# A change to a kernel

A Trainium2 kernel in raw Bass. Each change is traced through the code before it is run; then its result is given, and at the end why.

## The inputs

From the reference program:

~~~python
D_MODEL = 1024
BATCH = 1
SEQ = 256
DEPTH = 2
GRID_W = 64
CTX_LEN = 256
HEAD_DIM = 64
NORM_EPS = 1e-6
POOL_WIDTH = D_MODEL // 4
POOL_WINDOWS = (2, 4, 8, 16)
POOL_GROUP = POOL_WIDTH // 4
GLA_WIDTH = D_MODEL // 4
GLA_DK = 64
GLA_DV = 64
GLA_HEADS = GLA_WIDTH // GLA_DV
GLA_GATE_RANK = 16
GLA_GATE_NORM = 16.0
GLA_CHUNK = 64
ATTN_WIDTH = D_MODEL // 2
ATTN_Q_HEADS = ATTN_WIDTH // HEAD_DIM
ATTN_KV_HEADS = ATTN_Q_HEADS // 4
ATTN_KV_WIDTH = ATTN_KV_HEADS * HEAD_DIM
Q_BLOCK = 128
ROPE_THETA = 10000.0
MLP_HIDDEN = 4 * D_MODEL
IN_SIZES = (POOL_WIDTH,
            GLA_HEADS * GLA_DK, GLA_HEADS * GLA_DK,
            GLA_WIDTH, GLA_WIDTH,
            GLA_GATE_RANK, GLA_GATE_RANK,
            ATTN_WIDTH, ATTN_KV_WIDTH, ATTN_KV_WIDTH)
IN_WIDTH = sum(IN_SIZES)
MIX_WIDTH = POOL_WIDTH + GLA_WIDTH + ATTN_WIDTH
N_MIXERS = 2
RMS_EPS = 1e-6
L2_EPS = 1e-6
GDN_HEADS = 8
GDN_DK = 128
GDN_DV = 128
GDN_CONV = 4
GDN_CHUNK = 64
N_DIL_GROUPS = 3
def setup_inputs(seed=0):
    out = dict(first_inputs(seed))
    for name, value in second_inputs(seed + 1).items():
        if name != "x":
            out[name + "_2"] = value
    return out
def setup_inputs(seed=0):
    import zlib
    import numpy as np
    out = dict(_drawn_inputs(seed))
    spreads = {}
    factors = {'g_mix': 2.881,
     'b_gate': 7.24,
     'g_gla': 7.588,
     'g_q': 8.0,
     'g_k': 8.0,
     'norm_mix_2': 4.828,
     'norm_ffn_2': 5.134,
     'gdn_norm_w_2': 8.0,
     'dil_q_norm_2': 23.267,
     'dil_k_norm_2': 21.939}
    for name, (base, spread) in spreads.items():
        noise = np.random.default_rng([zlib.crc32(name.encode()), seed]).standard_normal(out[name].shape)
        drawn = base * np.exp(spread * noise) if base else spread * noise
        out[name] = __import__('jax').numpy.asarray(drawn.astype(out[name].dtype))
    for name, factor in factors.items():
        out[name] = (out[name] * factor).astype(out[name].dtype)
    return out
~~~

## The kernel

This version passes the check below. Parts that the changes do not touch are left out, as marked.

~~~python
from contextlib import ExitStack
import numpy as np
import concourse.bass as bass
from concourse import mybir
F32 = mybir.dt.float32
F32R = mybir.dt.float32r
U8 = mybir.dt.uint8
ALU = mybir.AluOpType
ACT = mybir.ActivationFunctionType
AX = mybir.AxisListType
D = 1024
UW = 2080
# ... lines 13 to 28 left out
class Made:
    def __init__(self, ins):
        self.ins = ins
    def then_inc(self, signal, *keys):
        by = signal.up(keys)
        if self.ins is not None:
            self.ins.then_inc(signal.sem, by)
class Engine:
# ... lines 37 to 40 left out
    def wait_ge(self, signal, key):
        if self.eng is None:
            return
        v = signal.at[key]
        if self.held.get(signal, 0) < v:
            self.held[signal] = v
            self.eng.wait_ge(signal.sem, v)
    def matmul(self, o, l, r, start, stop):
        return Made(None if self.eng is None else self.eng.matmul(o, l, r, start=start, stop=stop))
# ... lines 50 to 53 left out
    def transpose(self, o, i, idn):
        return Made(None if self.eng is None else self.eng.transpose(o, i, idn))
    def act(self, o, i, f, **k):
        return Made(None if self.eng is None else self.eng.activation(o, i, f, **k))
    def copy(self, o, i):
        return Made(None if self.eng is None else self.eng.tensor_copy(o, i))
    def tt(self, o, a, b, op):
        return Made(None if self.eng is None else self.eng.tensor_tensor(o, a, b, op))
    def ts(self, o, a, s1, s2, op0, op1=None):
        if self.eng is None:
            return Made(None)
        if s2 is None:
            return Made(self.eng.tensor_scalar(o, a, s1, None, op0))
        return Made(self.eng.tensor_scalar(o, a, s1, s2, op0, op1))
    def stt(self, o, a, s, b, op0, op1):
        return Made(None if self.eng is None else self.eng.scalar_tensor_tensor(o, a, s, b, op0, op1))
    def reduce(self, o, i, op, **k):
        return Made(None if self.eng is None else self.eng.tensor_reduce(o, i, AX.X, op, **k))
    def reciprocal(self, o, i):
        return Made(None if self.eng is None else self.eng.reciprocal(o, i))
# ... lines 74 to 79 left out
class Ring:
    def __init__(self, *banks):
        self.set(*banks)
    def set(self, *banks):
        self.banks, self.n = banks, 0
    def next(self):
        self.n += 1
        return self.banks[(self.n - 1) % len(self.banks)]
class Banks:
    def __init__(self, aps):
        self.aps, self.bank, self.before, self.had = aps, {}, {}, {}
    def take(self, key, ring):
        b = ring.next()
        self.bank[key], self.before[key] = b, self.had.get(b)
        self.had[b] = key
        return self.aps[b]
    def of(self, key):
        return self.aps[self.bank[key]]
class Tile:
    def __init__(self, i, j, name, idx, k0, nk, c0, n):
        self.i, self.j, self.name, self.idx, self.k0, self.nk, self.c0, self.n = i, j, name, idx, k0, nk, c0, n
    def of(self, ap):
        return ap[:, 0:self.nk * self.n].rearrange("p (k n) -> p k n", k=self.nk)
# ... lines 103 to 109 left out
def run(*streams):
    for g in streams:
        for _ in g:
            pass
# ... lines 114 to 119 left out
def program(nc, T, out):
    ctx = ExitStack()
    with ctx:
# ... lines 123 to 129 left out
        AR = sb("AR", 15360)
# ... lines 131 to 136 left out
        X2 = alias("X2", 2048, F32, th0 + 4 * 2048), alias("X3", 2048, F32, th0 + 4 * 6144)
# ... lines 138 to 145 left out
        XR = sb("XR", 4096)
# ... lines 147 to 153 left out
        banks = Banks([ctx.enter_context(nc.psum_tensor(f"ps{i}", [128, 512], F32))[:, :] for i in range(8)])
        gring, ring, oring, aring, lring, pring = [Ring(0) for _ in range(6)]
# ... lines 156 to 159 left out
        IDN, TRIF, TRIB, SSUF, SPRE, ONE16, MSKT, MSKN = [cf(i) for i in range(8)]
# ... lines 161 to 163 left out
        def small(n):
            a = at[0]
            at[0] += n
            assert at[0] <= 1744
            return SM[:, a:a + n]
        NH = small(32)
        VC = small(68)
        BMC = small(96)
        CWC = small(96)
        MODC = small(192).rearrange("p (l s j k) -> p l s j k", l=2, s=2, j=6)
        GS = small(64).rearrange("p (l s j k) -> p l s j k", l=2, s=2, j=2)
        GQK = small(256).rearrange("p (l a d) -> p l a d", l=2, a=2)
        GGLA = small(128).rearrange("p (l d) -> p l d", l=2)
        GNW = small(128)
        DQK = small(128).rearrange("p (a d) -> p a d", a=2)
        ALD = small(16)
        WP = small(256).rearrange("p (l a d) -> p l a d", l=2, a=2)
        ecol = small(8)
        s_pj = [small(8) for _ in range(4)]
        s_at = [small(24) for _ in range(2)]
        s_tn = [small(2) for _ in range(4)]
        s_xg = [small(2) for _ in range(2)]
        s_gl = [small(8) for _ in range(2)]
# ... lines 187 to 193 stand in the diff
        SC2 = CF[:, 1536:1792].rearrange("p (k s) -> p k s", k=8)
        SEL = CF[:, 1792:1794]
        CROW = AR[0:2, 0:1024]
        signals = []
        def signal(name, by=1):
            s = Signal(ctx.enter_context(nc.semaphore(name)), by)
            signals.append(s)
            return s
        ld_c, ld_id, ld_x, ld_ctx, ld_small, ld_wg, ld_cf, ld_mu, ld_gf, ld_row, ld_di, ld_lm, ld_xr, st_out = [
            signal(n, 16) for n in ("ld_c", "ld_id", "ld_x", "ld_ctx", "ld_small", "ld_wg", "ld_cf", "ld_mu",
                                    "ld_gf", "ld_row", "ld_di", "ld_lm", "ld_xr", "st_out")]
        w_land = [signal(f"w_land{i}", 16) for i in range(NRAW)]
        act_c, dve_c, pe_c, pool_c = [signal(n) for n in ("act_const", "dve_const", "pe_const", "pool_const")]
        act_w, dve_w = signal("w_hi"), signal("w_lo")
        pe_gemm = signal("gemm")
# ... lines 209 to 215 stand in the diff
        act_hd, pool_hd, dve_hd = [signal(n) for n in ("hid_act", "hid_pool", "hid_dve")]
        act_gd, dve_gd, pe_gd, pool_gd = [signal(n) for n in ("gdn_act", "gdn_dve", "gdn_pe", "gdn_pool")]
        act_iv, dve_iv, pe_iv, pool_iv = [signal(n) for n in ("inv_act", "inv_dve", "inv_pe", "inv_pool")]
        act_op, dve_op, pe_op, pool_op = [signal(n) for n in ("opd_act", "opd_dve", "opd_pe", "opd_pool")]
        pe, act, dve, pool, sp = [Engine() for _ in range(5)]
        def wait_free(key):
            had = banks.before.get(key)
            if had is None or pe.eng is None:
                return
            for s in signals:
                if ("free", had) in s.at:
                    pe.wait_ge(s, ("free", had))
                    return
            raise KeyError(had)
        tiles, split_tiles, tile_of = [], [], {}
        turns = [0]
        def use(name, idx, k0, nk, c0, n, split=True, own=None):
            key = (name, idx, k0, c0)
# ... lines 234 to 275 left out
        def act_splits(now):
            while due(act.j, now):
                t = split_tiles[act.j]
                had = held(t)
                for h, a, b in halves_of(t):
# ... lines 281 to 283 left out
                    act.act(t.hi[:, a:b], t.raw[:, a:b], ACT.Copy).then_inc(act_w, ("hi", t.i, h))
# ... lines 285 to 297 left out
        def pe_rows(key, ws, tls, lhs, need, r=gring, apart=False):
            n, nk = ws[0][5], sum(w[3] for w in ws)
            for (c, w), ti in row_steps(ws, tls, apart):
# ... lines 301 to 306 left out
                for k in range(t.nk):
                    kk = t.k0 - ws[0][2] + k
                    pe.wait_ge(dve_w, ("lo", t.i, 2 * k // t.nk))
# ... lines 310 to 312 left out
                said = [("used", t.i)] if ti == tls[-1] else []
                if c == len(ws) - 1:
                    said.append(("acc", key, ti))
                if said:
                    m.then_inc(pe_gemm, *said)
                yield
        def act_rows(key, ws, tls, evac=None, apart=False):
# ... lines 320 to 325 left out
        def dve_rows(key, ws, tls, evac=None, apart=False):
# ... lines 327 to 332 left out
        def pool_rows(key, ws, tls, evac=None):
# ... lines 334 to 356 left out
        def act_modulate(m):
# ... lines 358 to 360 left out
            act.act(ROWS, banks.of(("mod", m)), ACT.Copy).then_inc(act_mod, ("free", ("mod", m)), ("row", m))
# ... lines 362 to 368 left out
        def dve_modturn(m):
# ... lines 370 to 372 left out
            dve.copy(MODC[:, l, :, ch // 2, 4 * (ch % 2):4 * (ch % 2) + 4], b[:, 0:8].rearrange("p (k s) -> p s k", s=2)).then_inc(
# ... lines 374 to 378 left out
        def dve_modend(l, c0, c1):
# ... lines 380 to 382 left out
            for sq in range(2):
                dve.tt(MODC[:, l, sq, js], MODC[:, l, sq, js], BMv[:, l, js], ALU.add).then_inc(dve_mod, ("bias", l, c1))
            dve.wait_ge(dve_mod, ("bias", l, c1))
            for j in range(2):
                if c0 <= 6 * j + 2 < c1:
                    for sq in range(2):
                        dve.stt(GS[:, l, sq, j, :], MODC[:, l, sq, 3 * j + 1, :], 1.0, VCv[:, j, l, :], ALU.add, ALU.mult).then_inc(
# ... lines 390 to 418 left out
        def act_square(t, ti, c, junk=None):
            said = ("sq", t, ti, c)
# ... lines 421 to 427 left out
            act.act(o, XRt[:, ti, 512 * c:512 * c + 512], ACT.Square, accum_out=s_tn[ti][:, c:c + 1]).then_inc(act_tn, said)
        def pool_rstd(t, ti):
            s = s_tn[ti]
            pool.wait_ge(act_tn, ("sq", t, ti, 1))
            pool.tt(s[:, 0:1], s[:, 0:1], s[:, 1:2], ALU.add).then_inc(pool_tn, ("sum", t, ti))
            pool.wait_ge(pool_tn, ("sum", t, ti))
            pool.ts(s[:, 0:1], s[:, 0:1], 1.0 / D, EPS, ALU.mult, ALU.add).then_inc(pool_tn, ("mean", t, ti))
            pool.wait_ge(pool_tn, ("mean", t, ti))
            pool.tt(s[:, 0:1], s[:, 0:1], NH[:, 0:1], ALU.pow).then_inc(pool_tn, ("rstd", t, ti))
        def dve_norm(t, ti, had=None, row=None):
# ... lines 438 to 443 left out
            if row is None:
                dve.ts(xb, XRt[:, ti, :], s, None, ALU.mult).then_inc(dve_tn, ("xn", t, ti))
            else:
                dve.stt(xb, XRt[:, ti, :], s, row, ALU.mult, ALU.mult).then_inc(dve_tn, ("xn", t, ti))
# ... lines 448 to 458 left out
        def act_turned(t, ti, modulated):
            hi, _, cs = block(t, ti)
            xb = XNb[ti % 2]
            for h in range(2):
# ... lines 463 to 465 left out
                if not modulated:
                    act.act(hi[:, ks, cs], h4(b), ACT.Copy).then_inc(act_tn, ("hi", t, ti, h))
                    continue
                g, sh, done = gain_of(t, ti)
                if h == 0:
                    act.wait_ge(dve_mod, done)
                    for i in range(4):
                        m = act.act(xb[:, 128 * i:128 * i + 128], b[:, 128 * i:128 * i + 128], ACT.Identity, scale=g[:, i:i + 1],
                                    bias=sh[:, i:i + 1])
# ... lines 475 to 478 left out
                act.act(hi[:, ks, cs], h4(xb[:, 512 * h:512 * h + 512]), ACT.Copy).then_inc(act_tn, ("hi", t, ti, h))
# ... lines 480 to 525 left out
        def sp_start():
            sp.dma(CROW[0:1, :], T["c_ctx"].rearrange("(a n) -> a n", a=1)).then_inc(ld_c, "c_ctx")
            sp.dma(CROW[1:2, :], T["c"]).then_inc(ld_c, "c")
            sp.dma(CF[:, 0:128], T["cf"][:, 0:128]).then_inc(ld_id, "idn")
        def pe_start():
            b = banks.take("crow", ring)
            pe.wait_ge(act_c, "silu")
            pe.wait_ge(ld_id, "idn")
# ... lines 534 to 547 left out
            pe.transpose(b[:, 256:352], CWR, IDN[0:96, 0:96]).then_inc(pe_c, "cols")
            for ti in range(4):
                pe_norm("in0", ti)
        def act_start():
# ... lines 552 to 567 left out
            act.dma(AR[:, 12544:13568], T["mu"]).then_inc(ld_mu, "mu")
# ... lines 569 to 571 left out
        def dve_start():
# ... lines 573 to 575 left out
            dve.wait_ge(ld_id, "idn")
            dve.reduce(SEL, IDN.rearrange("p (g c) -> p c g", g=4)[:, 0:2, :], ALU.add).then_inc(dve_c, "sel")
            dve.wait_ge(pe_c, "crow")
            dve.wait_ge(dve_c, "sc0")
            dve.copy(SC2[:, :, 0:2], banks.of("crow")[:, 0:16].rearrange("p (k s) -> p k s", k=8)).then_inc(dve_c, ("free", "crow"), "sc")
# ... lines 581 to 588 left out
            dve.copy(CWC, b[:, 256:352]).then_inc(dve_c, ("free", "cols"), "cols")
# ... lines 590 to 595 left out
            dve.copy(MU[:, :], AR[:, 12544:13568]).then_inc(dve_c, "mu")
# ... lines 597 to 687 left out
        def act_given(l, n, ti):
# ... lines 689 to 704 left out
            elif n == "pq":
                act.act(PU[ti], ps[:, 0:256], ACT.Copy).then_inc(act_pj, ("p", l, ti))
                act.act(st[:, 0:256], ps[:, 256:512], ACT.Copy).then_inc(act_pj, ("free", ((n, l), ti)), ("row", l, n, ti))
        def act_feature(l, n, ti):
# ... lines 709 to 715 left out
            if n == "akv":
                act.act(KT[:, cs], b[:, 0:128], ACT.Copy).then_inc(act_pj, free, ("kt", l, ti))
            elif n == "aq":
                act.act(QT[sq][:, :, ss], h4(b), ACT.Copy, scale=0.125).then_inc(act_pj, free, ("qt", l, ti))
            else:
                to, scale, what = (GQT, 0.125, "gq") if n == "pq" else (GKT, 1.0, "gk")
                act.act(to[sq][:, :, ss], b[:, 0:256].rearrange("p (a t) -> p a t", a=2), ACT.Copy, scale=scale).then_inc(
                    act_pj, free, (what, l, ti))
        def pool_project(p):
# ... lines 725 to 728 left out
            for s in range(len(steps) + LAG):
                if s < len(steps) and steps[s][1] == 1:
                    n, c, ti = steps[s]
                    if n in ("akv", "aq"):
# ... lines 733 to 735 left out
                        pool.ts(sv, sv, 1.0 / 64, EPS, ALU.mult, ALU.add).then_inc(pool_pj, ("mean", l, n, ti))
# ... lines 737 to 744 left out
        def dve_project(p):
            l = PASSES[p][0]
            steps = PSTEPS[p]
            for s in range(len(steps) + LAG):
# ... lines 749 to 757 left out
                if r := given(steps, s - LAG):
                    if r[0] == "gr":
                        b = banks.of(("f", l, "gr", r[2]))
                        dve.wait_ge(pe_pj, ("turn", l, "gr", r[2]))
                        dve.copy(RT[0:32, 128 * r[2]:128 * r[2] + 128], b[0:32, 0:128]).then_inc(
                            dve_pj, ("free", ("f", l, "gr", r[2])), ("rt", l, r[2]))
                yield
        def dve_given(l, n, ti):
            ps = banks.of(((n, l), ti))
            if n in ("akv", "aq"):
# ... lines 768 to 770 left out
                if n == "akv":
                    dve.copy(UA[:, ti, :], ps[:, 128:256]).then_inc(dve_pj, ("av", l, ti))
                dve.reduce(s[:, 0:nh], st[:, 0:64 * nh].rearrange("p (h d) -> p h d", h=nh), ALU.add).then_inc(dve_pj, ("sum", l, n, ti))
            elif n == "kv":
# ... lines 775 to 777 left out
                if ti < 2:
                    if ti in UPD[l]:
                        dve.copy(UK[:, ti, :], ps[:, 0:256])
                    else:
                        dve.copy(UK[:, ti, :], ps[:, 0:256]).then_inc(dve_pj, free, ("gv", l, ti))
                if ti in UPD[l]:
# ... lines 784 to 786 left out
                    dve.copy(st[:, 0:256], ps[:, 0:256]).then_inc(dve_pj, free, ("gv", l, ti), ("row", l, n, ti))
        def dve_qk(l, n, ti):
# ... lines 789 to 819 left out
            dve.tt(st[:, 0:w], st[:, 0:w], RTM[:, 0:w], ALU.add).then_inc(dve_pj, ("row", *k))
# ... lines 821 to 843 left out
        STEPS = [(qt, a) for qt in range(2) for a in range(4)]
# ... lines 845 to 863 left out
        def pe_attention(l, sq):
            nk = 2 + 2 * sq
            for step in range(len(STEPS) + TAIL):
                if step < len(STEPS):
                    qt, a = STEPS[step]
                    pe.wait_ge(act_pj, ("qt", l, 2 * sq + qt))
                    for tj in range(nk):
                        pe.wait_ge(act_pj, ("kt", l, tj))
                    for v in range(2):
                        p = slice(64 * v, 64 * v + 64)
                        b = att_take("s", l, sq, step, v)
                        if (sq, v) == (0, 1):
                            pe.wait_ge(pe_at, ("s", l, sq, step, 0))
                        pe.matmul(b, QT[sq][p, a, 128 * qt:128 * qt + 128], KT[p, 0:128 * nk], True, True).then_inc(pe_at, ("s", l, sq, step, v))
                u = step - 2
                if 0 <= u < len(STEPS):
                    qt, a = STEPS[u]
# ... lines 881 to 893 left out
                    m.then_inc(pe_at, ("o", l, sq, u))
# ... lines 895 to 914 left out
        def act_exp(l, sq, step, v):
            qt, a = STEPS[step]
# ... lines 917 to 955 left out
        def dve_attention(l, sq):
            for step in range(len(STEPS) + TAIL):
                if step < len(STEPS):
                    qt, a = STEPS[step]
                    mx = s_at[qt][:, 0:8].rearrange("p (v a) -> p v a", v=2)[:, :, a]
# ... lines 961 to 1096 left out
        def pe_gla(l, sq):
# ... lines 1098 to 1110 left out
            if g.full:
                for i in range(2):
                    b = key("cum", i)
                    pe.wait_ge(V, ("la", l, i))
                    for d, tri in enumerate((TRIF, TRIB)):
                        for a in range(2):
                            n0 = 256 * d + 128 * a
# ... lines 1118 to 1149 left out
            for li, s in enumerate(GSTEPS):
# ... lines 1151 to 1159 left out
                for i in range(2):
                    for a in range(2):
                        n0 = 256 * i + 128 * a
# ... lines 1163 to 1171 left out
            for d in range(2):
                for a in range(2):
                    n0 = 256 * d + 128 * a
# ... lines 1175 to 1189 left out
            for i, ti in enumerate(g.tl):
                for f, a in ((0, 0), (0, 1), (1, 0), (1, 1)):
                    h, o = 2 * a + f, bf[f][:, 128 * i + 64 * a:128 * i + 64 * a + 64]
                    p = slice(64 * f, 64 * f + 64)
                    n0 = 512 * f + 256 * i + 128 * a
# ... lines 1195 to 1214 left out
            def of(*k):
                return banks.of(("gla", l, sq, *k)), ("free", ("gla", l, sq, *k))
# ... lines 1217 to 1278 left out
            def of(*k):
                return banks.of(("gla", l, sq, *k)), ("free", ("gla", l, sq, *k))
# ... lines 1281 to 1713 left out
        def act_final():
            for c in range(2):
                for ti in TLS:
# ... lines 1717 to 1719 left out
                    act.act(XNb[ti % 2][:, 512 * c:512 * c + 512], XG[:, ti - 2, 512 * c:512 * c + 512], ACT.Square,
                            accum_out=s_xg[ti - 2][:, c:c + 1]).then_inc(act_tn, ("sq", "gdn", ti, c))
# ... lines 1722 to 1866 left out
        def act_conv(c):
            b = banks.of((("qkv", c), 0))
            act.wait_ge(pe_gemm, ("acc", ("qkv", c), 0))
            for f in range(2):
# ... lines 1871 to 1878 left out
                said = [("free", (("qkv", c), 0))] if f == 1 else []
# ... lines 1880 to 1926 left out
        def dve_l2(c0, scale):
# ... lines 1928 to 1931 left out
            dve.ts(r, banks.of(("l2s", c0))[:, 0:16], 16.0 * scale, EPS * scale, ALU.mult, ALU.add).then_inc(
# ... lines 1933 to 1948 left out
        def act_gates_of_rule():
            act.wait_ge(dve_gd, "ab")
            act.act(BE, BE, ACT.Exp, scale=-1.0).then_inc(act_gd, "be")
# ... lines 1952 to 1954 left out
            act.act(ALD[:, 0:8], ALD[:, 0:8], ACT.Exp).then_inc(act_gd, "ald")
            act.wait_ge(act_gd, "dg0")
            act.act(sv, sv, ACT.Exp, scale=-1.0).then_inc(act_gd, "dg1")
            act.wait_ge(act_gd, "dg1")
            act.act(sv, sv, ACT.Ln, bias=1.0).then_inc(act_gd, "dg2")
        def dve_gates_of_rule():
            sv = s_dg.rearrange("p (t h) -> p t h", t=2)
            dve.wait_ge(act_gd, "be")
            dve.ts(BE, BE, 1.0, None, ALU.add).then_inc(dve_gd, "be1")
            dve.wait_ge(dve_gd, "be1")
            dve.reciprocal(BE, BE).then_inc(dve_gd, "be")
            dve.wait_ge(act_gd, "dg2")
            dve.stt(Av, Av, 0.0, sv, ALU.max, ALU.add).then_inc(dve_gd, "sp")
# ... lines 1968 to 1971 left out
            dve.ts(Av, Av, -16.0, None, ALU.mult).then_inc(dve_gd, "g")
# ... lines 1973 to 2057 left out
        def act_inverses():
            for gi in range(4):
                act.wait_ge(dve_iv, ("ex", gi))
                act.act(EXb[gi], EXb[gi], ACT.Exp, scale=-1.0).then_inc(act_iv, ("ex", gi))
# ... lines 2062 to 2064 left out
            for li in range(1, 7):
                for gi in range(4):
# ... lines 2067 to 2069 left out
                    act.act(CP[gi], banks.of(("c", li, gi))[:, 0:256], ACT.Copy).then_inc(act_iv, ("free", ("c", li, gi)), ("c", li, gi))
# ... lines 2071 to 2074 left out
                for gi in range(4):
                    act.wait_ge(pe_iv, ("t", li, gi))
                    act.act(half(TB[gi], 0, li), half(banks.of(("t", li, gi)), 0, li), ACT.Copy).then_inc(
# ... lines 2078 to 2104 left out
        def dve_inverses():
# ... lines 2106 to 2119 left out
            for gi in range(4):
                dve.wait_ge(pool_iv if gi % 2 else dve_iv, ("mask", 0, gi))
                dve.tt(h4(TB[gi]), mid(IDN, 4), h4(EXb[gi]), ALU.subtract).then_inc(dve_iv, ("t", gi))
                dve.wait_ge(pe_iv, ("mt", gi))
                dve.tt(h4(TTb[gi]), mid(IDN, 4), h4(banks.of(("mt", gi))), ALU.subtract).then_inc(
# ... lines 2125 to 2168 left out
        def act_operands():
            for gi, (ch, hg) in enumerate(GROUPS):
                if ch == 1:
                    act.wait_ge(dve_op, ("ex", gi))
                    act.act(ERb[hg], banks.of(("osum", gi)), ACT.Exp).then_inc(act_op, ("free", ("osum", gi)), ("er", hg))
                ex = OEX[gi % 3]
                act.wait_ge(dve_op, ("ex", gi))
                act.act(ex, ex, ACT.Exp).then_inc(act_op, ("ex", gi))
# ... lines 2177 to 2407 left out
        def act_value(gi):
            act.wait_ge(pe_op, ("val", gi))
            act.act(VN[gi], banks.of(("val", gi)), ACT.Copy).then_inc(act_op, ("free", ("val", gi)), ("vn", gi))
# ... lines 2411 to 2413 left out
        def act_outturn(gi):
# ... lines 2415 to 2417 left out
            act.act(OH[:, 4 * hg:4 * hg + 4, 128 * ch:128 * ch + 128], h4(banks.of(("ot", gi))), ACT.Copy).then_inc(act_op, ("oh", gi))
        def act_chunks():
            act_value(0)
            for hg in range(2):
                act.wait_ge(pe_op, ("wt", hg))
                act.act(NB[2 + hg], banks.of(("wt", hg)), ACT.Copy, scale=-1.0).then_inc(act_op, ("free", ("wt", hg)), ("wt", hg))
            act.wait_ge(pe_op, ("s1", 0))
            act.act(S1[0], banks.of(("s1", 0)), ACT.Copy).then_inc(act_op, ("free", ("s1", 0)), ("s1", 0))
# ... lines 2426 to 2435 left out
        def dve_value(gi):
            dve.wait_ge(pe_op, ("val", gi))
            dve.copy(VN[gi], banks.of(("val", gi))).then_inc(dve_op, ("free", ("val", gi)), ("vn", gi))
        def dve_outsum(gi):
            dve.wait_ge(act_op, ("sq", gi))
            dve.reduce(s_go[gi], h4(VBb[gi]), ALU.add).then_inc(dve_op, ("osum", gi))
# ... lines 2442 to 2450 left out
        def dve_chunks():
            dve_value(1)
            dve.wait_ge(pe_op, ("s1", 1))
            dve.copy(S1[1], banks.of(("s1", 1))).then_inc(dve_op, ("free", ("s1", 1)), ("s1", 1))
# ... lines 2455 to 2468 left out
        def pool_chunks():
            for gi, (ch, hg) in enumerate(GROUPS):
                s = s_go[gi]
                pool.wait_ge(dve_op, ("osum", gi))
                pool.ts(s, s, 1.0 / 128, EPS, ALU.mult, ALU.add).then_inc(pool_op, ("mean", gi))
# ... lines 2474 to 2535 left out
        def act_ffn(l, t):
            def rounded(c):
                _, tb, hi, _ = ffn_parts(c)
                act.wait_ge(pool_hd, ("fm", l, c))
                act.act(hi, tb, ACT.Copy).then_inc(act_hd, ("fh", l, c))
# ... lines 2541 to 2556 left out
        def dve_ffn(l, t):
# ... lines 2558 to 2561 left out
            for c in range(11):
                for x, o in enumerate(ffn_parts(c)[0:2]):
# ... lines 2564 to 2567 left out
                        dve.wait_ge(*((pool_hd, ("fm", l, c - 4)) if x == 0 else (dve_hd, ("f", l, c - 4))))
                    for f in range(2):
                        dve_halves(dve_hd, o[:, 256 * f:256 * f + 256], ("f", l, c, x), f, ("sum", l, c, x, f))
            rest(10)
            dve_out(("fd", l), fd_spec(l), t)
# ... lines 2573 to 2581 stand in the diff
        DSTEPS += [("v", g, c, ti) for g in range(3) for c in range(2) for ti in TLS]
        def d_spec(kind, x):
            c0 = 1536 * DQKS[x][1] + 512 * DQKS[x][0] if kind == "qk" else 3072 + 512 * x
            return spec("dil_w_in_2", 0, 0, 8, c0, 512)
        def d_given(s):
            return DSTEPS[s] if 0 <= s < len(DSTEPS) and DSTEPS[s][2] == 1 else None
# ... lines 2588 to 2590 left out
        def pe_dproject():
            for s in range(len(DSTEPS) + LAG):
                if s < len(DSTEPS):
                    kind, x, c, ti = DSTEPS[s]
                    if c == 0 and ti == 2:
                        g = pe_rows(("d" + kind, x), d_spec(kind, x), TLS, rows_of("dil"), normed("dil"))
                    next(g)
                if (r := d_given(s - LAG)) and r[0] == "qk":
                    x, ti = r[1], r[3]
                    b = banks.take(("dt", x, ti), ring)
                    wait_free(("dt", x, ti))
                    pe.wait_ge(pool_pj, ("drow", x, ti))
                    n = nrm_of(x, ti)[0]
# ... lines 2604 to 2609 stand in the diff
                if s < len(DSTEPS):
                    kind, x, c, ti = DSTEPS[s]
                    if ti == 2:
                        w = d_spec(kind, x)[c]
                        act_splits(tile_of[w[0], w[1], w[2], w[4]])
                    if c == 1 and kind == "qk":
                        n, had, _ = nrm_of(x, ti)
                        act.wait_ge(pe_gemm, ("acc", ("dqk", x), ti))
                        if had:
                            act.wait_ge(pe_pj, ("dturn", *had))
                        act.act(n, banks.of((("dqk", x), ti)), ACT.Square).then_inc(act_pj, ("dsq", x, ti))
                    if c == 1 and kind == "v" and ti == 2:
                        act.wait_ge(pe_gemm, ("acc", ("dv", x), ti))
                        act.act(VD[:, 0, 512 * x:512 * x + 512], banks.of((("dv", x), ti)), ACT.Copy).then_inc(
                            act_pj, ("free", (("dv", x), ti)), ("dv", x))
                if (r := d_given(s - LAG)) and r[0] == "qk":
                    x, ti = r[1], r[3]
                    g, kind = DQKS[x]
                    act.wait_ge(pe_pj, ("dturn", x, ti))
# ... lines 2629 to 2634 stand in the diff
                if c == 1 and kind == "qk":
                    sv = nrm_of(x, ti)[2]
                    pool.wait_ge(dve_pj, ("dsum", x, ti))
                    pool.ts(sv, sv, 1.0 / 64, EPS, ALU.mult, ALU.add).then_inc(pool_pj, ("dmean", x, ti))
                    pool.wait_ge(pool_pj, ("dmean", x, ti))
                    pool.tt(sv, sv, NH[:, 0:8], ALU.pow).then_inc(pool_pj, ("drstd", x, ti))
                if (r := d_given(s - 1)) and r[0] == "qk":
                    x, ti = r[1], r[3]
# ... lines 2643 to 2648 stand in the diff
                kind, x, c, ti = DSTEPS[s]
                if ti == 2:
                    w = d_spec(kind, x)[c]
                    dve_splits(tile_of[w[0], w[1], w[2], w[4]])
                if c == 1 and kind == "qk":
                    n, _, sv = nrm_of(x, ti)
                    dve.wait_ge(act_pj, ("dsq", x, ti))
                    dve.reduce(sv, n.rearrange("p (h d) -> p h d", h=8), ALU.add).then_inc(dve_pj, ("dsum", x, ti))
                if c == 1 and kind == "v" and ti == 3:
                    dve.wait_ge(pe_gemm, ("acc", ("dv", x), ti))
                    dve.copy(VD[:, 1, 512 * x:512 * x + 512], banks.of((("dv", x), ti))).then_inc(dve_pj, ("free", (("dv", x), ti)), ("dv", x))
                if (r := d_given(s - 1)) and r[0] == "qk":
                    x, ti = r[1], r[3]
                    n, _, sv = nrm_of(x, ti)
# ... lines 2663 to 2776 stand in the diff
        def advance(g, n):
            for _ in range(n):
                next(g)
        def part(g, n):
            for _ in range(n):
                next(g, None)
# ... lines 2783 to 2829 left out
        def pe_program():
# ... lines 2831 to 2850 left out
            lring.set(6, 7)
            next(order)
            gring.set(0, 1, 2, 3)
            lring.set(4, 5)
            ring.set(6, 7)
            next(order)
            aring.set(0, 1, 2)
            lring.set(3, 4, 5)
            oring.set(6)
            ring.set(7)
            next(order)
            gring.set(0, 1, 2, 3)
            ring.set(4, 5, 6)
            run(order)
            pe_final()
            ring.set(5, 6, 7)
            oring.set(4)
            pe_gdn()
# ... lines 2869 to 2877 stand in the diff
        def act_program():
            act_start()
            run(common_order(act_project, act_attention, act_pooling, act_gla, act_mods, act_work, lambda sq, _: act_next(sq)))
# ... lines 2881 to 2888 stand in the diff
            dve_start()
            run(common_order(dve_project, dve_attention, dve_pooling, dve_gla, dve_mods, dve_work, lambda sq, _: dve_next(sq)))
# ... lines 2891 to 2898 stand in the diff
            pool_start()
            order = common_order(pool_project, nothing, nothing, pool_gla, nothing, pool_work, lambda sq, _: pool_next(sq))
            advance(order, 2)
            pool.wait_ge(pe_gl[0], ("turn", 0))
            pool.dma(XRt[:, 0:2, :], T["ctx"][0].rearrange("(t p) d -> p t d", p=128)).then_inc(ld_xr, ("rows", 0))
            next(order)
# ... lines 2905 to 2907 left out
            advance(order, 3)
            pool.wait_ge(pe_at, ("s", 1, 1, len(STEPS) - 1, 1))
            pool_row("gdn")
            next(order)
# ... lines 2912 to 2914 left out
            pool.wait_ge(pe_at, ("o", 1, 1, len(STEPS) - 1))
            pool.wait_ge(dve_pj, ("row", 1, "akv", 3))
            pool.dma(GF, T["g_final"].partition_broadcast(128)).then_inc(ld_gf, "gf")
            run(order)
            pool_final()
            pool_gdn()
            pool.wait_ge(dve_tn, ("xn", "ffn0", 3))
# ... lines 2922 to 2928 stand in the diff
            pool_ffn(1)
        def sp_program():
            sp_start()
            load_weights()
# ... lines 2933 to 2944 left out
        banks.had = {}
# ... lines 2946 to 2998 left out
    for g, (span, dil) in enumerate(((128, 1), (128, 4), (128, 16))):
# ... lines 3000 to 3023 left out
~~~

## The check

Each version is built for the chip and then run in the instruction-level simulator with its race detector on. The run must end, and the outputs must be finite and agree with the reference within bounds. A version can fail by a data race, a semaphore race, a deadlock, NaN or inf, wrong values, a read of memory that it has not written, or a refusal by the build. The simulator fills memory that was never written with NaN and refuses most reads of bytes that still belong to an earlier tile. The race detector takes semaphore waits and drains, with what follows from them, as order. Queue order serves between TensorE's matmuls and transposes, except in the row-tile case below; on another engine it does not order a compute instruction's write after an earlier compute instruction's read, whatever the distance. It also counts as data races, when nothing orders them, two engines on one PSUM bank and 32-partition quadrant, reads included; two matmuls from different row tiles of one tiling mode into one bank and quadrant; and two Pool instructions in which different Q7 cores both read or both write the same 16 partitions, the cores being counted from each operand's start partition. A wait on an engine's compute instruction covers its earlier compute instructions. Most reads of SBUF or PSUM bytes last written under another tensor's name are refused, padding included.

## Change 1, to the kernel above

~~~diff
--- before.py
+++ after.py
@@ -187,7 +187,7 @@
         s_l2 = [small(16) for _ in range(2)]
         s_dg = small(16)
         s_go = [small(4) for _ in range(4)]
-        s_da = [small(3) for _ in range(8)]
+        s_dau = small(24)
         RT = R8[:, 0:512]
         WG = R8[:, 512:1536].rearrange("p (l n) -> p l n", l=2)
         ROWS = CF[:, 1024:1536]
@@ -209,7 +209,7 @@
         act_mod, pe_mod, dve_mod = signal("mod_row"), signal("mod_turn"), signal("mod_col")
         act_tn, pool_tn, dve_tn, pe_tn = [signal(n) for n in ("norm_act", "norm_rstd", "norm_dve", "norm_turn")]
         act_pj, pool_pj, dve_pj, pe_pj = [signal(n) for n in ("feat_act", "feat_pool", "feat_dve", "feat_turn")]
-        pe_at, act_at, dve_at = [signal(n) for n in ("att_pe", "att_act", "att_dve")]
+        pe_at, act_at, dve_at, pool_at = [signal(n) for n in ("att_pe", "att_act", "att_dve", "att_pool")]
         pe_mx, act_mx, dve_mx = [signal(n) for n in ("mix_pe", "mix_act", "mix_dve")]
         pe_gl, act_gl, dve_gl, pool_gl = [[signal(f"{n}{q}") for q in range(2)] for n in ("gla_pe", "gla_act", "gla_dve", "gla_pool")]
         pe_ga, act_ga, dve_ga, dve_rs, pool_rs = [signal(n) for n in ("gate_pe", "gate_act", "gate_dve", "res_dve", "res_pool")]
@@ -2573,9 +2573,11 @@
         QTd, KTd = [AR[:, 3072 * i:3072 * i + 3072].rearrange("p (c t) -> p c t", c=12) for i in range(2)]
         VD = AR[:, 6144:9216].rearrange("p (t n) -> p t n", t=2)
         NRM = [AR[:, 9216 + 512 * i:9728 + 512 * i] for i in range(4)]
-        PBd = [AR[:, 11264 + 768 * i:12032 + 768 * i] for i in range(3)]
-        PTd = [XR[:, 768 * i:768 * i + 768] for i in range(2)]
-        LG = [X2[0][:, 768 * i:768 * i + 768] for i in range(2)]
+        LG = [[X2[i][:, 768 * v:768 * v + 768] for v in range(2)] for i in range(2)]
+        PBd = [[AR[:, 9216 + 1536 * i + 768 * v:9984 + 1536 * i + 768 * v] for v in range(2)] for i in range(3)]
+        PTd = [[x[:, 768 * v:768 * v + 768] for v in range(2)] for x in (XR[:, 0:1536], AR[:, 13824:15360])]
+        DG = [[XR[:, 1536 + 256 * i + 128 * v:1664 + 256 * i + 128 * v] for v in range(2)] for i in range(2)]
+        DSM = [(s[0:2], s[2:4], s[4:6]) for s in [[s_dau[:, 6 * i + j:6 * i + j + 1] for j in range(6)] for i in range(4)]]
         DI = PMD[:, 0:1536].rearrange("p (t g n) -> p t g n", t=2, g=3)
         DQKS = [(g, kind) for g in range(3) for kind in range(2)]
         DSTEPS = [("qk", x, c, ti) for x in range(6) for c in range(2) for ti in TLS]
@@ -2604,6 +2606,7 @@
                     for i in range(4):
                         m = pe.transpose(b[:, 128 * i:128 * i + 128], n[:, 128 * i:128 * i + 128], IDN)
                     m.then_inc(pe_pj, ("dturn", x, ti))
+                yield
         def act_dproject():
             act.wait_ge(pe_gemm, ("acc", (("fd", 0), 1), 3))
             for s in range(len(DSTEPS) + LAG):
@@ -2629,6 +2632,7 @@
                     dst = (KTd if kind else QTd)[:, 4 * g:4 * g + 4, 128 * ti - 256:128 * ti - 128]
                     act.act(dst, h4(banks.of(("dt", x, ti))), ACT.Copy, scale=1.0 if kind else 0.125).then_inc(
                         act_pj, ("free", ("dt", x, ti)), "dqk")
+                yield
         def pool_dproject():
             for s in range(len(DSTEPS)):
                 kind, x, c, ti = DSTEPS[s]
@@ -2643,6 +2647,7 @@
                     n3 = nrm_of(x, ti)[0].rearrange("p (h d) -> p h d", h=8)
                     pool.wait_ge(dve_pj, ("dnorm", x, ti))
                     pool.tt(n3, n3, mid(DQK[:, DQKS[x][1], :], 8), ALU.mult).then_inc(pool_pj, ("drow", x, ti))
+                yield
         def dve_dproject():
             dve.wait_ge(pe_gemm, ("acc", (("fd", 0), 1), 3))
             for s in range(len(DSTEPS)):
@@ -2663,114 +2668,161 @@
                     dve.wait_ge(pool_pj, ("drstd", x, ti))
                     dve.tt(n.rearrange("p (h d) -> p h d", h=8), banks.of((("dqk", x), ti)).rearrange("p (h d) -> p h d", h=8),
                            last(sv, 64), ALU.mult).then_inc(dve_pj, ("free", (("dqk", x), ti)), ("dnorm", x, ti))
-        DUNITS = [(h, qt) for h in range(8) for qt in range(2)]
+                yield
+        DUNITS = [(c, qt) for c in range(4) for qt in range(2)]
+        DTAIL = 3
         def slope(g, h):
             return float(np.float32(2.0) ** np.float32(-8.0 * (8 * g + h + 1) / 24.0))
+        def dil(project, attention):
+            advance(project, len(DSTEPS) - 4)
+            next(attention)
+            advance(project, 2)
+            next(attention)
+            run(project, attention)
+        def d_logits(u):
+            n = 128 * (DUNITS[u][1] + 1)
+            def of(v, g):
+                if n == 128:
+                    return ("ds", u, v), 128 * g
+                return (("ds", u, v), 256 * g) if g < 2 else (("ds", u, 2), 256 * v)
+            return n, of
+        def d_banks(u):
+            return range(3 if DUNITS[u][1] else 2)
+        def d_turned(u):
+            if DUNITS[u][1] == 0:
+                return [[(v, 0, 3)] for v in range(2)]
+            return [[(0, 0, 4)], [(1, 0, 4)], [(0, 4, 2), (1, 4, 2)]]
         def pe_dattention():
-            for step in range(len(DUNITS) + 3):
+            for step in range(len(DUNITS) + DTAIL):
+                if step == 2:
+                    ring.set(0, 1, 2, 3, 7, 5, 6)
                 if step < len(DUNITS):
-                    h, qt = DUNITS[step]
-                    n, p = 128 * (qt + 1), slice(64 * (h % 2), 64 * (h % 2) + 64)
-                    b1, b2 = [banks.take(("ds", j, step), ring) for j in range(2)]
-                    wait_free(("ds", 0, step))
-                    wait_free(("ds", 1, step))
+                    c, qt = DUNITS[step]
+                    n, of = d_logits(step)
+                    for j in d_banks(step):
+                        banks.take(("ds", step, j), ring)
+                    for j in d_banks(step):
+                        wait_free(("ds", step, j))
                     pe.wait_ge(act_pj, "dqk")
-                    for g in range(3):
-                        o = b1[:, 256 * g:256 * g + n] if g < 2 else b2[:, 0:n]
-                        m = pe.matmul(o, QTd[p, 4 * g + h // 2, 128 * qt:128 * qt + 128], KTd[p, 4 * g + h // 2, 0:n], True, True)
-                    m.then_inc(pe_at, ("ds", step))
+                    for x in range(3):
+                        for v, g in ((0, x), (1, (x + 2) % 3)):
+                            p = slice(64 * v, 64 * v + 64)
+                            key, o = of(v, g)
+                            if qt and (v, g) == (0, 2):
+                                pe.wait_ge(pe_at, ("ds", step, 1, 2))
+                            pe.matmul(banks.of(key)[:, o:o + n], QTd[p, 4 * g + c, 128 * qt:128 * qt + 128], KTd[p, 4 * g + c, 0:n],
+                                      True, True).then_inc(pe_at, ("ds", step, v, g))
                 u = step - 2
                 if 0 <= u < len(DUNITS):
-                    nk = 3 * (DUNITS[u][1] + 1)
-                    pe.wait_ge(dve_at, ("dn", u))
-                    for c0 in range(0, nk, 4):
-                        key = ("dp", u, c0)
-                        b = banks.take(key, ring)
-                        wait_free(key)
-                        for i in range(min(4, nk - c0)):
-                            m = pe.transpose(b[:, 128 * i:128 * i + 128], PBd[u % 3][:, 128 * (c0 + i):128 * (c0 + i) + 128], IDN)
-                        m.then_inc(pe_at, key)
+                    pe.wait_ge(pool_at, ("dg", u))
+                    for j, blocks in enumerate(d_turned(u)):
+                        banks.take(("dp", u, j), ring)
+                        wait_free(("dp", u, j))
+                        b, x = banks.of(("dp", u, j)), 0
+                        for v, k0, nk in blocks:
+                            pe.wait_ge(act_at, ("de", u, v))
+                            for k in range(k0, k0 + nk):
+                                m = pe.matmul(b[:, 128 * x:128 * x + 128], PBd[u % 3][v][:, 128 * k:128 * k + 128], DG[u % 2][v], True, True)
+                                x += 1
+                        m.then_inc(pe_at, ("dp", u, j))
                 u = step - 3
                 if 0 <= u < len(DUNITS):
-                    h, qt = DUNITS[u]
-                    nq, p = qt + 1, slice(64 * (h % 2), 64 * (h % 2) + 64)
-                    if h % 2 == 0 and qt == 0:
-                        banks.take(("do", h // 2), oring)
-                        wait_free(("do", h // 2))
-                    b = banks.of(("do", h // 2))
-                    pe.wait_ge(act_at, ("dp", u, 0))
-                    if nq == 2:
-                        pe.wait_ge(dve_at, ("dp", u, 4))
+                    c, qt = DUNITS[u]
+                    nq = qt + 1
+                    if qt == 0:
+                        banks.take(("do", c), oring)
+                        wait_free(("do", c))
+                    b = banks.of(("do", c))
+                    for j in d_banks(u):
+                        pe.wait_ge(act_at, ("dp", u, j))
                     for x in range(3):
                         pe.wait_ge(act_pj, ("dv", x))
                         pe.wait_ge(dve_pj, ("dv", x))
                     for i in range(3 * nq):
                         g, kt = i // nq, i % nq
-                        m = pe.matmul(b[p, 128 * qt:128 * qt + 128], VD[:, kt, 512 * g + 64 * h:512 * g + 64 * h + 64],
-                                      PTd[u % 2][:, 128 * i:128 * i + 128], i == 0, i == 3 * nq - 1)
+                        for v in range(2):
+                            n0 = 512 * g + 128 * c + 64 * v
+                            m = pe.matmul(b[64 * v:64 * v + 64, 128 * qt:128 * qt + 128], VD[:, kt, n0:n0 + 64],
+                                          PTd[u % 2][v][:, 128 * i:128 * i + 128], i == 0, i == 3 * nq - 1)
                     m.then_inc(pe_at, ("do", u))
+                yield
         def act_dattention():
-            for step in range(len(DUNITS) + 3):
+            for step in range(len(DUNITS) + DTAIL):
                 if step < len(DUNITS):
                     n = 128 * (DUNITS[step][1] + 1)
-                    s = s_da[step % 8]
-                    act.wait_ge(dve_at, ("dm", step))
+                    mx, l, _ = DSM[step % 4]
                     if step >= 3:
-                        act.wait_ge(pe_at, ("dp", step - 3, 4 if DUNITS[step - 3][1] else 0))
-                    act.act(PBd[step % 3][:, 0:3 * n], LG[step % 2][:, 0:3 * n], ACT.Exp, bias=s[:, 0:1], accum_out=s[:, 1:2]).then_inc(
-                        act_at, ("de", step))
+                        for j in d_banks(step - 3):
+                            act.wait_ge(pe_at, ("dp", step - 3, j))
+                    for v in range(2):
+                        act.wait_ge(dve_at, ("dm", step, v))
+                        act.act(PBd[step % 3][v][:, 0:3 * n], LG[step % 2][v][:, 0:3 * n], ACT.Exp, bias=mx[v], accum_out=l[v]).then_inc(
+                            act_at, ("de", step, v))
                 u = step - 2
                 if 0 <= u < len(DUNITS):
-                    n = 128 * min(4, 3 * (DUNITS[u][1] + 1))
-                    act.wait_ge(pe_at, ("dp", u, 0))
                     if u >= 2:
                         act.wait_ge(pe_at, ("do", u - 2))
-                    act.act(PTd[u % 2][:, 0:n], banks.of(("dp", u, 0))[:, 0:n], ACT.Copy).then_inc(
-                        act_at, ("free", ("dp", u, 0)), ("dp", u, 0))
+                    for j, blocks in enumerate(d_turned(u)):
+                        act.wait_ge(pe_at, ("dp", u, j))
+                        b, x = banks.of(("dp", u, j)), 0
+                        for v, k0, nk in blocks:
+                            m = act.act(PTd[u % 2][v][:, 128 * k0:128 * k0 + 128 * nk], b[:, 128 * x:128 * x + 128 * nk], ACT.Copy)
+                            x += nk
+                        m.then_inc(act_at, ("free", ("dp", u, j)), ("dp", u, j))
                 u = step - 3
-                if 0 <= u < len(DUNITS) and u % 4 == 3:
-                    c = u // 4
+                if 0 <= u < len(DUNITS) and DUNITS[u][1]:
+                    c = DUNITS[u][0]
                     act.wait_ge(pe_at, ("do", u))
                     act.wait_ge(pe_gemm, ("acc", ("dv", 2), 3))
                     act.act(OH[:, c, :], banks.of(("do", c))[:, 0:256], ACT.Copy).then_inc(act_at, ("doh", c))
+                yield
+        def pool_dattention():
+            pool.wait_ge(ld_id, "idn")
+            for step in range(len(DUNITS) + DTAIL):
+                u = step - 1
+                if 0 <= u < len(DUNITS):
+                    r = DSM[u % 4][2]
+                    pool.wait_ge(dve_at, ("dr", u))
+                    if u >= 2:
+                        for j in d_banks(u - 2):
+                            pool.wait_ge(pe_at, ("dp", u - 2, j))
+                    for v in range(2):
+                        m = pool.ts(DG[u % 2][v], IDN, r[v], None, ALU.mult)
+                    m.then_inc(pool_at, ("dg", u))
+                yield
         def dve_dattention():
             dve.wait_ge(ld_di, "di")
-            for step in range(len(DUNITS) + 3):
+            for step in range(len(DUNITS) + DTAIL):
                 if step < len(DUNITS):
-                    h, qt = DUNITS[step]
-                    n = 128 * (qt + 1)
-                    s, lg = s_da[step % 8], LG[step % 2]
-                    dve.wait_ge(pe_at, ("ds", step))
-                    if step >= 2:
-                        dve.wait_ge(act_at, ("de", step - 2))
-                    for g in range(3):
-                        b = banks.of(("ds", g // 2, step))
-                        o = b[:, 256 * g:256 * g + n] if g < 2 else b[:, 0:n]
-                        dve.stt(lg[:, n * g:n * g + n], DI[:, qt, g, 0:n], -slope(g, h), o, ALU.mult, ALU.add).then_inc(
-                            dve_at, ("dl", step), *([("free", ("ds", g // 2, step))] if g else []))
-                    dve.wait_ge(dve_at, ("dl", step))
-                    dve.reduce(s[:, 0:1], lg[:, 0:3 * n], ALU.max, negate=True).then_inc(dve_at, ("dm", step))
+                    c, qt = DUNITS[step]
+                    n, of = d_logits(step)
+                    mx = DSM[step % 4][0]
+                    for v in range(2):
+                        lg = LG[step % 2][v]
+                        if step >= 2:
+                            dve.wait_ge(act_at, ("de", step - 2, v))
+                        for g in range(3):
+                            key, o = of(v, g)
+                            dve.wait_ge(pe_at, ("ds", step, v, g))
+                            said = [("free", ("ds", step, v))] if g == (1 if qt else 2) else [("free", ("ds", step, 2))] if g == 2 and v else []
+                            dve.stt(lg[:, n * g:n * g + n], DI[:, qt, g, 0:n], -slope(g, 2 * c + v), banks.of(key)[:, o:o + n],
+                                    ALU.mult, ALU.add).then_inc(dve_at, ("dl", step, v), *said)
+                        dve.wait_ge(dve_at, ("dl", step, v))
+                        dve.reduce(mx[v], lg[:, 0:3 * n], ALU.max, negate=True).then_inc(dve_at, ("dm", step, v))
                 u = step - 1
                 if 0 <= u < len(DUNITS):
-                    n = 128 * (DUNITS[u][1] + 1)
-                    s, p = s_da[u % 8], PBd[u % 3]
-                    dve.wait_ge(act_at, ("de", u))
-                    dve.reciprocal(s[:, 2:3], s[:, 1:2]).then_inc(dve_at, ("dr", u))
-                    dve.wait_ge(dve_at, ("dr", u))
-                    dve.ts(p[:, 0:3 * n], p[:, 0:3 * n], s[:, 2:3], None, ALU.mult).then_inc(dve_at, ("dn", u))
-                u = step - 2
+                    _, l, r = DSM[u % 4]
+                    for v in range(2):
+                        dve.wait_ge(act_at, ("de", u, v))
+                        m = dve.reciprocal(r[v], l[v])
+                    m.then_inc(dve_at, ("dr", u))
+                u = step - 3
                 if 0 <= u < len(DUNITS) and DUNITS[u][1]:
-                    dve.wait_ge(pe_at, ("dp", u, 4))
-                    if u >= 2:
-                        dve.wait_ge(pe_at, ("do", u - 2))
-                    dve.copy(PTd[u % 2][:, 512:768], banks.of(("dp", u, 4))[:, 0:256]).then_inc(
-                        dve_at, ("free", ("dp", u, 4)), ("dp", u, 4))
-                u = step - 3
-                if 0 <= u < len(DUNITS) and u % 4 == 3:
-                    c = u // 4
+                    c = DUNITS[u][0]
                     dve.wait_ge(act_at, ("doh", c))
                     dve.tt(OL[:, c, :], banks.of(("do", c))[:, 0:256], OH[:, c, :].bitcast(F32), ALU.subtract).then_inc(
                         dve_at, ("free", ("do", c)), ("dol", c))
+                yield
         def dil_need(k, ti):
             pe.wait_ge(dve_at, ("dol", k))
         DIL_OUT = [spec("dil_w_out_2", 0, 0, 4, 512 * c, 512) for c in range(2)]
@@ -2869,9 +2921,7 @@
             ring.set(4, 5, 6)
             pe_ffn(0, "dil")
             ring.set(5, 6, 7)
-            pe_dproject()
-            ring.set(0, 1, 2, 3, 5, 6, 7)
-            pe_dattention()
+            dil(pe_dproject(), pe_dattention())
             ring.set(4, 5, 6)
             pe_out("do", DIL_OUT, rows_of("dil"), dil_need, "ffn1")
             pe_ffn(1, None)
@@ -2881,8 +2931,7 @@
             act_final()
             act_gdn()
             act_ffn(0, "dil")
-            act_dproject()
-            act_dattention()
+            dil(act_dproject(), act_dattention())
             act_out("do", DIL_OUT, "ffn1")
             act_ffn(1, None)
         def dve_program():
@@ -2891,8 +2940,7 @@
             dve_final()
             dve_gdn()
             dve_ffn(0, "dil")
-            dve_dproject()
-            dve_dattention()
+            dil(dve_dproject(), dve_dattention())
             dve_out("do", DIL_OUT, "ffn1")
             dve_ffn(1, None)
         def pool_program():
@@ -2922,7 +2970,7 @@
             pool_row("dil")
             pool_ffn(0)
             pool_out("dil")
-            pool_dproject()
+            dil(pool_dproject(), pool_dattention())
             pool.wait_ge(dve_tn, ("xn", "dil", 3))
             pool_row("ffn1")
             pool_out("ffn1")
~~~

### Trace

**Step 1. The hunks.**
- `s_da` (8×3 columns of SM) becomes `s_dau = small(24)`, the same total.
- One new semaphore, `pool_at`.
- `LG`, `PBd`, `PTd` become pairs per head parity v. `DG` and `DSM` are new.
- The four `*_dproject` functions gain `yield`.
- `DUNITS` becomes 8 units (c, qt). `dil` interleaves projection and attention. The attention functions are rewritten, and `pool_dattention` is new.
- The four programs call `dil`. The `ring.set` moves into attention step 2.

**Step 2. Layout, in columns.** `PBd` spans AR 9216..13824 and `PTd[1]` AR 13824..15360, which is the end of `sb("AR", 15360)`. `PTd[0]` is XR 0..1536 and `DG` XR 1536..2048. `LG[1]` now lies in X3, columns 0..1536 of 2048. `PBd[0]` (9216..10752) overlaps NRM[0..2], and `PBd[1]` (10752..12288) overlaps NRM[2..3]. Other users of X3 and of AR 13824.. are left out.

**Step 3. Interleave.** DSTEPS has 24 qk steps and 12 v steps, 36 in all. `advance(project, 32)` emits s=0..31, then attention step 0, s=32 and 33, attention step 1, then the rest. LAG is left out. For LAG ≤ 8 the last "dqk" (s=23+LAG) precedes attention step 0 on the Scalar queue.

Does the Exp into `PBd[0]` overrun a live NRM? It follows "dm", which follows "ds", which follows `pe.wait_ge(act_pj, "dqk")`. That last copy waited on "dturn" of the last transposes, so every NRM access is ordered before it.

**Step 4. Banks.** `ring.set(5, 6, 7)` holds for steps 0 and 1, and the 12 "dt" takes return it to bank 5.
- Step 0: ds(0,0)=5, ds(0,1)=6.
- Step 1: ds(1,0)=7, ds(1,1)=5, ds(1,2)=6.
- From step 2 the ring is (0,1,2,3,7,5,6).
- Step 2: ds=0,1 and dp(0)=2,3.
- Step 3: ds=7,5,6 and dp(1)=0,1,2.
- Step 4: ds=3,7 and dp(2)=5,6.
- Step 5: ds=0,1,2 and dp(3)=3,7,5.

Every "ds" key has a "free". For qt=0 it comes at g=2 for each v. For qt=1 it comes at g=1 for each v, and for bank 2 at (g=2, v=1). Every "dp" key is freed by its last Scalar copy.

**Step 5. Cycles?** TensorE step 1 needs free ds(0,·) from Vector step 0, which needs only TensorE step 0. In step 3, dp(1,0) needs free ds(2,0) from Vector step 2, which needs "de" 0. dp(1,2) needs free dp(0,0) from Scalar step 2: its Exp needs "dm" 2, and its copy needs dp(0) from TensorE step 2. TensorE step 4 needs free dp(0,1) and free ds(3,0). Pool "dg" u needs "dr" u from Vector step u+1, which needs TensorE step u+1 and "de" u. All these waits point backward, so no deadlock forms.

**Step 6. Row tiles among the logit matmuls.** v=0 uses partitions 0..63 and v=1 uses 64..127. The issue order is (0,0),(1,2),(0,1),(1,0),(0,2),(1,1). For qt=1 bank ds(·,2) receives both (1,2) and (0,2). The line `pe.wait_ge(pe_at, ("ds", step, 1, 2))` orders them. On reuse of a bank the free chain passes through a wait on the earlier matmul, which covers that case.

**Step 7. Vector reads of a logit bank against TensorE writes to it.** The old code signalled `("ds", step)` once, after all three matmuls. The new code waits per piece: `dve.wait_ge(pe_at, ("ds", step, v, g))`.

Step 0 has qt=0 and n=128, so `of(v, g)` gives `("ds", u, v), 128 * g`, and all three g of v=0 share bank 5. Each output is 128 queries by n keys, so it covers all four quadrants. The writes into bank 5 are:
- (0,0), first issued, columns 0..128, increment k+1;
- (0,1), third, columns 128..256, increment k+3;
- (0,2), fifth, columns 256..384, increment k+5.

The Vector's first `stt` (v=0, g=0) waits for k+1 only and reads bank 5, columns 0..128. Is that read ordered against matmuls (0,1) and (0,2)? Between the six matmuls TensorE waits on no Vector signal: `wait_free` and "dqk" come before the loop, and the only wait inside it is on `pe_at` and needs qt=1. The Vector's earlier waits on TensorE (`pe_gemm` "acc" up to s=31) concern instructions issued before step 0, and `Engine.wait_ge` raises the value only to the key named. So neither side is ordered after the other.

The Trainium skill, "PSUM — Partial Sum Buffer", states that two engines on one bank and quadrant collide even at disjoint columns, and that guarding goes by bank and quadrant. The check counts exactly this as a data race.

The same holds for qt=1: bank ds(1,0)=7 takes (0,0) at columns 0..256 and (0,1) at 256..512, and the read of g=0 is unordered with the third matmul. For v=1 the read of g=0 waits for the fourth matmul while (1,1), the sixth, writes the same bank. Here the v=0, g=2 wait already holds k+5, which is still short of k+6. The fault recurs in all 8 units.

**Step 8. Small columns.** `mx[v]` of slot step%4 is rewritten at step+4, after the wait on "de" step+2, which covers the Exp of the earlier step. `l[v]` is rewritten by the Exp at step+4 after "dm" step+4, which is later on the Vector queue than "dr" step. `r[v]` is rewritten at u+4 after "de" u+4, which waited on dp(u+1), issued after `pe.wait_ge(pool_at, ("dg", u+1))`. All three are ordered.

**Step 9. DG and the scaled transpose.** The Pool writes `DG[u % 2]` after the dp(u−2) waits, and TensorE reads it after "dg". The matmul computes PBd.T @ diag(r), which scales column q by r[q], the same normalisation as the removed `dve.ts`. All Pool operands are in SBUF and start at partition 0. The first writes into XR 1536..2048 follow "dr" 0. The last earlier reader of those columns is left out.

**Step 10. Output accumulation.** The two v groups write partitions 0..63 and 64..127 of one bank, which are different quadrants, so each `start` clears only its own bits. The qt=1 group starts after qt=0 has ended and leaves its data in place. The head index 2c+v matches `n0` and `slope`. The copies into `PTd` wait on ("do", u−2).

**Step 11. Weighing.** No refusal, cycle or wrong value shows in the printed lines. The bank conflict of step 7 does not depend on the schedule, because no semaphore chain orders the Vector read of bank 5 against the third and fifth matmuls. It is met in attention step 0, before the first use of `PBd`, `DG` or `LG[1]`, so it ranks above any fault from unseen users of those bytes. The forecast is a data race on a PSUM bank.

Verdict before the run: it fails with a data race (chance of passing: 6 in 100).

### Result

The version failed with a data race.

~~~text
PsumBankConflict: PSUM bank conflict (core 0): DVE READ(ps5) and the earlier PE WRITE(ps5) both use PSUM bank 5, partitions 0-31, and nothing orders them: the earlier instruction is PE instruction #7978 and engine DVE is only synchronized with PE instructions through #7974.
Prior Instruction I-9312 :  PE Matmult out=[dt.float32@ps5_set+256:[[512, 128], [1, 128]]] in=[dt.float32@AR_set+5120:[[15360, 64], [1, 128]], dt.float32@AR_set+2048:[[15360, 64], [1, 128]]] start_tensor_calc=True stop_tensor_calc=True tile_size=(64, 128) tile_position=(0, 0)  update:S[att_pe]++1
Current Instruction I-16299 : DVE TensorScalarPtr wait:S[att_pe]>=127 out=[dt.float32@X2_50_set:[[2048, 128], [1, 128]]] in=[dt.float32@PMD_set:[[2048, 128], [1, 128]], -0.7937005162239075, dt.float32@ps5_set:[[512, 128], [1, 128]]] op0=AluOpType.mult reverse0=False op1=AluOpType.add reverse1=False apply_transpose=False is_tensor_scalar_addr=False is_scalar_tensor_tensor=True is_tensor_tensor_scan=False negate_second_output=False  update:S[att_dve]++1
~~~

## Trying a fix

Step 7 found this. The prior write, #7978 at `ps5_set+256`, is (0,2); #7974 is (0,0), which `S[att_pe]>=127` covers. The read, with factor -0.7937, is v=0, g=0. Each bank's first read must wait for its last matmul: (0,1), (0,2) or (1,1).

~~~diff
--- before.py
+++ after.py
@@ -2804,5 +2804,5 @@
                         for g in range(3):
                             key, o = of(v, g)
-                            dve.wait_ge(pe_at, ("ds", step, v, g))
+                            dve.wait_ge(pe_at, ("ds", step, v, 1 if v or (qt and g < 2) else 2))
                             said = [("free", ("ds", step, v))] if g == (1 if qt else 2) else [("free", ("ds", step, 2))] if g == 2 and v else []
                             dve.stt(lg[:, n * g:n * g + n], DI[:, qt, g, 0:n], -slope(g, 2 * c + v), banks.of(key)[:, o:o + n],
~~~

For qt=0 the waits hold k+5 for v=0 and k+6 for v=1. For qt=1 they hold k+3 for bank 0, k+5 for bank 2 and k+6 for bank 1. Each covers the last write to its bank, and TensorE needs no Vector signal between the six matmuls, so no cycle forms. The main risk is an unseen user of X3 or of AR from column 13824, which the first fault could hide. Chance of passing: 82 in 100.

The patched version passed the check.

The run confirms that the patched waits close the conflict in the check, and the forecast's worry about X3 and AR from column 13824 did not come true there; the patched version was not run on a chip. The patch cures the fault with no needless order. It gives up the overlap of a read with later matmuls into its own bank, and keeps that with matmuls into other banks that are issued after the last one into its own bank. No other printed place needs mending.

## Why change 1 failed

The Trainium skill, "PSUM — Partial Sum Buffer", gives the rule: two engines on one bank and quadrant collide even at disjoint columns. Before the change, the single `("ds", step)` increment after the last matmul protected these reads. MATMULs complete in program order, so a wait for a bank's last matmul covers the earlier ones. A chip would be harmed whenever the accesses overlap: that page reports `PSUM_COLLISION`, status 1004 and wrong reads.

The trace in hindsight. Step 7 decided it, with step 4's bank 5 for ds(0,0), which the message confirms. The message names the fifth matmul, one of the two that step 7 listed. The v=1 and qt=1 cases were not reported; the patched version closes them with the same line.

Step 2 is false in "`PBd[1]` (10752..12288) overlaps NRM[2..3]": NRM[2] spans 10240..10752, so `PBd[1]` overlaps NRM[3] (10752..11264) alone.

Steps 3 and 4 rested on the left-out LAG. Steps 2 and 9 left open the unseen users of X3, AR 13824.. and XR 1536..2048. The patched version differs from the failing one in one wait only, and it passed, which settles these doubts for the check.

To carry over. When one signal after a group of matmuls is split into one signal per matmul, list for each PSUM bank all the matmuls that write it, and check that each read by another engine is ordered against every write into the same bank and quadrant, not only against the write of its own columns. Either the reader waits for the write, or TensorE waits for the read before it issues the write; where TensorE does not wait inside the group, the reader has to wait for the group's last write into that bank and quadrant.
